# A change to a kernel

A Trainium2 kernel in raw Bass. Each change is traced through the code before it is run; then its result is given, and at the end why.

## The inputs

From the reference program:

~~~python
D_MODEL = 1024
BATCH = 1
SEQ = 256
DEPTH = 2
N_MEM = 256
ATT_GROUPS = ((128, 1), (512, 4), (2048, 16))
N_ATT_GROUPS = len(ATT_GROUPS)
ATT_HEADS = 4
ATT_HEAD_DIM = 128
ATT_WIDTH = ATT_HEADS * ATT_HEAD_DIM
Q_BLOCK = 128
HGRN_EXPAND = 128
HGRN_WIDTH = D_MODEL
HGRN_HEADS = HGRN_WIDTH // HGRN_EXPAND
HGRN_CHUNK = 64
D_FF = 2816
X_HEADS = 4
X_HEAD_DIM = D_MODEL // X_HEADS
ROPE_THETA = 10000.0
EPS = 1e-6
IN_SIZES = (N_ATT_GROUPS * ATT_WIDTH,) * 3 + (HGRN_WIDTH,) * 4 + (D_MODEL,) * 2
N_IN = sum(IN_SIZES)
HEAD_DIM = 64
D_MIX = D_MODEL
N_HEADS_A = 4
N_HEADS_B = 4
N_HEADS_C = D_MIX // HEAD_DIM - N_HEADS_A - N_HEADS_B
ROPE_DIM = HEAD_DIM // 4
ROPE_THETA_2 = 500000.0
MOBA_BLOCK = 256
MOBA_TOPK = 3
DSA_TOPK = 256
IDX_HEADS = 8
IDX_DIM = 64
N_MOD = 9
RMS_EPS = 1e-6
NEG = -1e30
D_IN = sum(SPLIT_SIZES)
_drawn_inputs = setup_inputs
def setup_inputs(seed=0):
    out = dict(first_inputs(seed))
    for name, value in second_inputs(seed + 1).items():
        if name != "x":
            out[name + "_2"] = value
    return out
def setup_inputs(seed=0):
    import zlib
    import numpy as np
    out = dict(_drawn_inputs(seed))
    spreads = {}
    factors = {'ffn1_norm': 3.086,
     'hgrn_head_norm': 4.608,
     'xattn_norm': 8.0,
     'mem_norm': 7.478,
     'ffn2_norm': 3.87,
     'qk_g_2': 8.0,
     'out_g_2': 4.01}
    for name, (base, spread) in spreads.items():
        noise = np.random.default_rng([zlib.crc32(name.encode()), seed]).standard_normal(out[name].shape)
        drawn = base * np.exp(spread * noise) if base else spread * noise
        out[name] = __import__('jax').numpy.asarray(drawn.astype(out[name].dtype))
    for name, factor in factors.items():
        out[name] = (out[name] * factor).astype(out[name].dtype)
    return out
~~~

## The kernel

This version passes the check below. Parts that the changes do not touch are left out, as marked.

~~~python
from contextlib import ExitStack
import numpy as np
import concourse.bass as bass
from concourse import mybir
F32 = mybir.dt.float32
F32R = mybir.dt.float32r
BF16 = mybir.dt.bfloat16
I32 = mybir.dt.int32
U8 = mybir.dt.uint8
ACT = mybir.ActivationFunctionType
ALU = mybir.AluOpType
AX = mybir.AxisListType
P = 128
# ... lines 14 to 17 left out
D_FF = 2816
# ... lines 19 to 29 left out
HIGHS = 3
# ... lines 31 to 47 left out
HD = 64
HA, HB, HC = 4, 4, 8
# ... lines 50 to 56 left out
FFN_C = 0
Z_QI = FFN_C + FFN_TILES
Z_KI = Z_QI + 2
Z_B = Z_KI + 1
Z_A = Z_B + 2
Z_V = Z_A + 2
Z_C = Z_V + 4
Z_O = Z_C + 4
FFN_D = Z_O + 4
# ... lines 66 to 68 left out
    at = l * TILES_1
    return [at + t for t in (FFN_A, MIX, M_F, M_Q, M_I, M_QK, M_OG, M_YB, M_YA, M_KV0, M_OUT, M_KV1, X_Q, X_V, X_O,
                             FFN_B)]
def tiles_2(l):
    at = DEPTH * TILES_1 + l * TILES_2
    return [at + t for t in (FFN_C, Z_QI, Z_V, Z_O, FFN_D)]
ONE_TOTAL = dict(
    pool_chain=12, merged_hi=2, mem_hi_ready=1, att_hi_ready=8, silu_done=24, hidden_step=44, prod_done=24,
    x_ready=16, sq_ready=16, ss_ready=4, rstd_ready=4, h_ready=16, evac_done=54, forget_ready=1, log_ready=1,
    cumsum_ready=1, decay_arg=8, decay_exp=8, e_ready=8, level_done=18, level_used=18, a_zeroed=1, rot_done=12,
    rot_scaled=12, rope_done=12, o_done=2, o_copied=2, o_ss=1, o_var=1, o_rstd=1, o_ready=1, scores_done=8,
    scores_read=12, max_ready=8, exp_ready=8, probs_ready=8, pt_done=8, pt_ready=8, pv_done=8, att_ready=8,
# ... lines 81 to 86 left out
TWO_TOTAL = dict(
    pool_chain=7, silu_done=24, hidden_step=44, prod_done=24, x_ready=12, sq_ready=12, ss_ready=3, rstd_ready=3,
    h_ready=12, evac_done=15, rot_done=7, rot_scaled=7, rope_done=7, o_done=8, o_sq=4, o_ss=4, o_var=4, o_rstd=4,
    o_ready=4, scores_done=8, scores_read=8, max_ready=8, exp_ready=8, probs_ready=8, pt_done=8, pt_ready=8,
# ... lines 91 to 124 left out
def program(nc, x_t, mem_t, pos, stream, ada, vec, con, lmask, out):
    with ExitStack() as ctx:
# ... lines 127 to 140 left out
        hq_at = (nc.sbuf_base + 31) // 32 * 32
# ... lines 142 to 144 left out
        hb = sb("hb", [P, KD, T])
# ... lines 146 to 152 left out
        def at(name, shape, offset, dt=F32):
            return nc.alloc_sbuf_tensor_at(name, shape, dt, offset=offset)
# ... lines 155 to 159 left out
        mem_hi = at("mem_hi", [P, KD, T], qk_at + KD * T * 4, F32R)
        mem_lo = at("mem_lo", [P, KD, T], qk_at + 2 * KD * T * 4, F32R)
        o_hi = at("o_hi", [P, KD, T], hq_at, F32R)
        o_lo = at("o_lo", [P, KD, T], hi_at, F32R)
# ... lines 164 to 170 stand in the diff
        con_sb = sb("con_sb", [P, C_W])
        vec_sb = sb("vec_sb", [P, VEC_W])
        lm = sb("lm", [P, LEVELS, P], U8)
        cos1 = sb("cos1", [P, T])
# ... lines 175 to 190 left out
        ps = ctx.enter_context(nc.psum_tensor("ps", [P, 8, 512], F32))
# ... lines 192 to 194 left out
        ident, ones = C(C_ID, P), C(C_ONE, P)
# ... lines 196 to 199 left out
        for name in (
            "dve_chain", "act_chain", "pool_chain", "w_hi_ready", "w_lo_ready", "merged_hi", "mem_hi_ready", "att_hi_ready", "silu_done", "hidden_step", "prod_done", "x_ready", "sq_ready",
            "ss_ready", "rstd_ready", "h_ready", "evac_done", "forget_ready", "log_ready",
            "cumsum_ready", "decay_arg", "decay_exp", "e_ready", "level_done", "level_used", "a_zeroed", "rot_done",
            "rot_scaled", "rope_done", "o_done", "o_sq", "o_copied", "o_ss", "o_var", "o_rstd", "o_ready", "scores_done",
            "scores_read", "max_ready", "exp_ready", "probs_ready", "pt_done", "pt_ready", "pv_done",
# ... lines 206 to 213 left out
        S = type("S", (), s)
# ... lines 215 to 220 left out
        def nth(which, count):
            return base.get(which.num, 0) + count
# ... lines 223 to 229 left out
        def low(dve, p):
            if p >= TILES:
                return
            dve.wait_ge(S.w_hi_ready, p + 1)
            nc.vector.tensor_tensor(ring_lo[:, p % RING, :], ring[:, p % RING, :],
                                    w_hi[:, p % HIGHS, :].bitcast(F32), ALU.subtract).then_inc(S.w_lo_ready, 1)
# ... lines 236 to 244 left out
        def project(pe, p, bank, src, inputs=None, ready=S.h_ready):
            pe.wait_ge(S.w_lo_ready, p + 1)
            for n in range(2):
                for k in range(KD):
                    if inputs is not None and n == 0 and k % 2 == 0:
                        pe.wait_ge(ready, nth(ready, inputs + k // 2 + 1))
                    mm = triple(ps[:, bank, n * T:(n + 1) * T], weights(p, k * T + n * P, k * T + (n + 1) * P),
                                both(src, k), k == 0, k == KD - 1)
            mm.then_inc(S.tile_done, 1)
        def project_tok(pe, p, bank, src):
            pe.wait_ge(S.w_lo_ready, p + 1)
            for t in range(2):
                for k in range(KD):
                    mm = triple(ps[:, bank, t * T:(t + 1) * T], both(src, k, t * P, (t + 1) * P),
# ... lines 259 to 265 left out
        h2 = (h_hi, h_lo)
# ... lines 267 to 308 left out
        def norm_dve(dve, chain, n, shift=None):
            def scaled(q):
                part = e_buf[1][:, 2 * q:2 * q + 2, :]
                nc.vector.tensor_tensor(part, part, rstd[:].unsqueeze(1).broadcast_to([P, 2, T]),
# ... lines 313 to 334 left out
        def ffn_pe(pe, p0, f, n, between=None):
            def gate_up(i, t, inputs=None):
                for which, done in ((0, S.silu_done), (1, S.prod_done)):
# ... lines 338 to 341 left out
                    for a in range(2):
                        for k in range(KD):
                            if inputs is not None and which == 0 and a == 0 and k % 2 == 0:
                                pe.wait_ge(S.h_ready, nth(S.h_ready, inputs + k // 2 + 1))
                            mm = triple(ps[:, 2 * which + i % 2, a * T:(a + 1) * T],
                                        weights(p0 + t + which, k * T + a * P, k * T + (a + 1) * P),
                                        both(h2, k), k == 0, k == KD - 1)
# ... lines 349 to 364 left out
            gate_up(0, 0, inputs=4 * n)
# ... lines 366 to 450 left out
        def residual(dve, ready, bank, scale, then=None):
            for b in range(4):
                ready(b)
                if isinstance(scale, float):
                    part = x[:, 2 * b:2 * b + 2, :].rearrange("p k t -> p (k t)")
                    nc.vector.scalar_tensor_tensor(out=part, in0=ps[:, bank + b, :], scalar=scale, in1=part,
# ... lines 457 to 489 left out
        def mem_pe(pe, which):
# ... lines 491 to 494 left out
            for k in range(KD):
                mm = nc.tensor.matmul(ps[:, 1, 0:T], ones, hb[:, k, :], start=(k == 0), stop=(k == KD - 1))
            mm.then_inc(S.mem_ss, 1)
        def mem_act(act):
            act.wait_ge(S.mem_loaded, 16)
            nc.scalar.activation(hb[:], mem[:], ACT.Square).then_inc(S.mem_sq, 1)
            act.wait_ge(S.lb_arg, 1)
            nc.scalar.activation(lb[:], lb[:], ACT.Exp).then_inc(S.lb_exp, 1)
        def tables_act(act):
# ... lines 504 to 508 left out
            nc.scalar.activation(sin1[0:HD, :], sin1[0:HD, :], ACT.Sin, scale=-1.0)
            nc.scalar.activation(sin1[HD:P, :], sin1[HD:P, :], ACT.Sin)
# ... lines 511 to 556 left out
        b_flat = hb[:].rearrange("p k t -> p (k t)")
# ... lines 558 to 564 left out
        def upper(part, half):
            return part.rearrange("p (g two c) -> p g two c", two=2, c=half)[:, :, 1, :]
        def one_pe(pe, l):
# ... lines 568 to 581 left out
            project(pe, MIX, 0, h2, inputs=4)
            for n in range(1, 12):
                if n >= 3:
                    pe.wait_ge(S.evac_done, nth(S.evac_done, n - 2))
                (project_tok if n >= 8 else project)(pe, MIX + n, n % 3, h2)
            def level(i):
# ... lines 588 to 590 left out
                for g in range(2):
                    if i >= 1:
                        pe.wait_ge(S.level_used, nth(S.level_used, 2 * (i - 1) + g + 1))
                    for hd in range(4 * g, 4 * g + 4):
                        j = hd % 4
                        if i == 0:
                            mm = nc.tensor.matmul(ps[:, 4 + 2 * g, j * P:(j + 1) * P], sta[:, hd, 0:P],
                                                  mov[:, hd, P:T], start=True, stop=True)
                            continue
# ... lines 600 to 607 left out
            for i in range(LEVELS + 1):
                for n in (2 * i, 2 * i + 1):
                    pe.wait_ge(S.evac_done, nth(S.evac_done, 12 + n - 2))
                    (project if n < 12 else project_tok)(pe, M_QK + n, (12 + n) % 3, h2)
# ... lines 612 to 614 left out
            def gate_tile(n):
                pe.wait_ge(S.evac_done, nth(S.evac_done, 30 + n - 1 if n >= 2 else 30))
                project(pe, M_OG + n, n % 2, h2)
# ... lines 618 to 651 left out
            def flip(hd):
# ... lines 653 to 657 left out
                for g in range(NG):
                    for c, at in enumerate((g * P, 3 * P + g * T, 3 * P + g * T + P)):
                        mm = nc.tensor.transpose(flipped_block(3 * g + c), p[:, at:at + P], ident)
                mm.then_inc(S.pt_done, 1)
# ... lines 662 to 686 left out
            project(pe, M_YB, 4, (o_hi, o_lo))
            weigh(HEADS - 1)
            for b in (1, 2):
                project(pe, M_YB + b, 4 + b, (o_hi, o_lo))
            pe.wait_ge(S.att_ready, nth(S.att_ready, HEADS))
            project(pe, M_YB + 3, 7, (o_hi, o_lo))
            pe.wait_ge(S.evac_done, nth(S.evac_done, 42))
# ... lines 694 to 703 left out
            for n in range(2):
                pe.wait_ge(S.yb_used, nth(S.yb_used, n + 1))
                project(pe, M_KV0 + n, 4 + n, (mem_hi, mem_lo))
            pe.wait_ge(S.merged, nth(S.merged, 2))
            for b in range(4):
                project(pe, M_OUT + b, b, h2)
            pe.wait_ge(S.yb_used, nth(S.yb_used, 3))
            project(pe, M_KV1, 6, (mem_hi, mem_lo))
            norm_pe(pe, 2, e_buf[0])
            pe.wait_ge(S.yb_used, nth(S.yb_used, 4))
            project(pe, M_KV1 + 1, 7, (mem_hi, mem_lo))
            def x_scores(hd):
                pe.wait_ge(S.evac_done, nth(S.evac_done, 46 + hd + 1))
# ... lines 717 to 724 left out
            def x_flip(hd):
# ... lines 726 to 728 left out
                for kt in range(2):
                    for t in range(2):
                        mm = nc.tensor.transpose(ps[:, 6 + hd % 2, kt * T + t * P:kt * T + (t + 1) * P],
                                                 prob[hd % 2][:, t * T + kt * P:t * T + (kt + 1) * P], ident)
                mm.then_inc(S.pt_done, 1)
            def x_value(hd):
                pe.wait_ge(S.evac_done, nth(S.evac_done, 46 + hd + 1))
                project_tok(pe, X_V + hd, hd, (mem_hi, mem_lo))
            def x_weigh(hd):
                pe.wait_ge(S.evac_done, nth(S.evac_done, 50 + hd + 1))
# ... lines 739 to 747 left out
            project(pe, X_Q, 0, h2, inputs=8)
            project(pe, X_Q + 1, 1, h2)
            x_scores(0)
            project(pe, X_Q + 2, 2, h2)
            x_scores(1)
            x_flip(0)
            project(pe, X_Q + 3, 3, h2)
# ... lines 755 to 767 left out
            project(pe, X_O, 4, h2, inputs=HEADS, ready=S.att_ready)
            for b in range(1, 4):
                project(pe, X_O + b, 4 + b, h2)
            norm_pe(pe, 3, e_buf[0])
            ffn_pe(pe, FFN_B, 1, 3)
        def one_act(act, l, chain):
# ... lines 774 to 798 left out
            def evac(p, out, bank, func=ACT.Copy, scale=1.0):
                act.wait_ge(S.tile_done, p + 1)
                src = ps[:, bank, :]
                if len(out.shape) == 3:
                    src = src.rearrange("p (a t) -> p a t", a=2)
                nc.scalar.activation(out, src, func, scale=scale).then_inc(S.evac_done, 1)
                high(act, p + HIGHS)
            for n in range(4):
                evac(M_F + n, hk[:, 2 * n:2 * n + 2, :], n % 3, ACT.Exp, -1.0)
            for n in range(4):
                evac(M_Q + n, hq[:, 2 * n:2 * n + 2, :], (4 + n) % 3, ACT.Copy, P ** -0.5)
            evac(M_I, hi[:, :, 0:T], 8 % 3)
            nc.scalar.preload_act_table_set("natural_log_exp_and_others")
            act.wait_ge(S.forget_ready, nth(S.forget_ready, 1))
            nc.scalar.activation(hb[:], hb[:], ACT.Ln).then_inc(S.log_ready, 1)
            for n in range(1, 4):
                evac(M_I + n, hi[:, :, n * T:(n + 1) * T], (8 + n) % 3)
            def turn(n):
# ... lines 817 to 819 left out
                for a, b in ((0, HD), (HD, 0)):
                    ins = nc.scalar.activation(turned[n % 2][a:a + HD, :, :],
                                               ps[b:b + HD, (12 + n) % 3, :].rearrange("p (a t) -> p a t", a=2),
# ... lines 823 to 827 left out
            for i in range(LEVELS + 1):
                if i < LEVELS:
                    decay(i)
                for n in (2 * i, 2 * i + 1):
# ... lines 832 to 834 left out
                    evac(M_QK + n, dst, (12 + n) % 3)
            def gate(n):
                if n < 4:
                    if n == 0:
                        act.wait_ge(S.e_ready, nth(S.e_ready, LEVELS))
                    evac(M_OG + n, hb[:, 2 * n:2 * n + 2, :], n % 2, ACT.Silu)
                else:
# ... lines 842 to 844 left out
                    evac(M_OG + n, buf[:, 2 * (n % 4):2 * (n % 4) + 2, :], n % 2, ACT.Tanh, 0.5)
            gate(0)
            gate(1)
            for g in range(2):
                act.wait_ge(S.o_done, nth(S.o_done, g + 1))
                act.wait_ge(S.level_done, nth(S.level_done, 2 * LEVELS + 2))
                part = ps[:, 4 + 2 * g:6 + 2 * g, :].rearrange("p b (a t) -> p (b a) t", a=2)
                nc.scalar.activation(hk[:, 4 * g:4 * g + 4, :], part, ACT.Copy)
                nc.scalar.activation(hq[:, 4 * g:4 * g + 4, :], part, ACT.Square).then_inc(S.o_copied, 1)
# ... lines 854 to 860 left out
            def exps(hd):
                act.wait_ge(S.max_ready, nth(S.max_ready, hd + 1))
                p = prob[hd % 2]
                nc.scalar.activation(p[:, 0:3 * P], p[:, 0:3 * P], ACT.Exp, bias=small[:, 0:1],
                                     accum_out=small[:, 2:3])
                nc.scalar.activation(p[:, 3 * P:], p[:, 3 * P:], ACT.Exp, bias=small[:, 1:2],
                                     accum_out=small[:, 3:4]).then_inc(S.exp_ready, 1)
            def flipped(hd):
                act.wait_ge(S.pt_done, nth(S.pt_done, hd + 1))
                if hd >= 1:
                    act.wait_ge(S.pv_done, nth(S.pv_done, hd))
                pt = prob_t[:].rearrange("p a b -> p (a b)")
                nc.scalar.activation(pt[:, 0:8 * P], ps[:, 2:4, :].rearrange("p b t -> p (b t)"), ACT.Copy)
                nc.scalar.activation(pt[:, 8 * P:], flipped_block(8), ACT.Copy).then_inc(S.pt_ready, 1)
# ... lines 875 to 878 left out
            for hd in range(HEADS):
                exps(hd)
# ... lines 881 to 887 left out
                flipped(hd)
# ... lines 889 to 903 left out
            def kv_evac(n):
                evac(M_KV0 + n if n < 2 else M_KV1 + n - 2, qk[:, 2 * n:2 * n + 2, :], 4 + n)
            def q_evac(n):
                evac(X_Q + n, hk[:, 2 * n:2 * n + 2, :], n)
            def v_evac(n):
                evac(X_V + n, val[:, :, n * T:(n + 1) * T], n)
# ... lines 910 to 928 left out
            def x_flipped(hd):
                act.wait_ge(S.pt_done, nth(S.pt_done, HEADS + hd + 1))
# ... lines 931 to 971 left out
        def one_dve(dve, l, chain):
# ... lines 973 to 1006 left out
            dve.wait_ge(S.evac_done, nth(S.evac_done, 4))
# ... lines 1008 to 1020 left out
            nc.vector.tensor_scalar(hb[:], hk[:], 2.0 ** -64, None, ALU.max).then_inc(S.forget_ready, 1)
# ... lines 1022 to 1030 left out
            def args(i):
# ... lines 1032 to 1037 left out
                b_lo, b_hi = halves(hb, half)
                if half == 2 * RUN:
                    e = e_buf[i % 2][:].rearrange("p k (c n) -> p k c n", n=RUN)
                    b = hb[:].rearrange("p k (c n) -> p k c n", n=RUN)
# ... lines 1042 to 1054 left out
            def factors(i):
                if i == 0:
                    dve.wait_ge(S.evac_done, nth(S.evac_done, 8))
# ... lines 1058 to 1062 left out
            def gather(i):
                if i == 0:
                    dve.wait_ge(S.a_zeroed, nth(S.a_zeroed, 1))
                for g in range(2):
# ... lines 1067 to 1070 left out
                    else:
                        src = ps[:, 4 + 2 * g:6 + 2 * g, :].rearrange("p b (a two t) -> p (b a) two t", a=2, two=2)
                        for t in range(2):
                            dst, mask, part = a_hg[:, 4 * g:4 * g + 4, 2 * t, :], lm[:, i - 1, :], src[:, :, t, :]
                            if i == LEVELS:
                                ins = nc.vector.copy_predicated(dst, mask.unsqueeze(1).broadcast_to([P, 4, P]), part)
                                continue
                            c = levels[i]
                            shape = [P, 4, P // (2 * c), c]
                            ins = nc.vector.copy_predicated(
                                dst.rearrange("p a (g two c) -> p a g two c", two=2, c=c)[:, :, :, 1, :],
                                upper(mask, c).unsqueeze(1).broadcast_to(shape),
                                part[:, :, 0:P // 2].rearrange("p a (g c) -> p a g c", c=c))
# ... lines 1084 to 1112 left out
            def o_gated():
                dve.wait_ge(S.evac_done, nth(S.evac_done, 34))
                for hd in range(HG):
                    ins = nc.vector.scalar_tensor_tensor(out=hk[:, hd, :], in0=hk[:, hd, :],
                                                         scalar=v_now[:, V1_HEAD + hd:V1_HEAD + hd + 1],
                                                         in1=hb[:, hd, :], op0=ALU.mult, op1=ALU.mult)
# ... lines 1119 to 1130 left out
            def soften(hd, parts, count, mask, scale, at):
                p = prob[hd % 2]
                dve.wait_ge(S.scores_done, nth(S.scores_done, count + 1))
                for src, lo, hi_ in parts:
                    if mask is None:
                        ins = nc.vector.tensor_scalar(p[:, lo:hi_], src, scale, None, ALU.mult)
                    else:
                        ins = nc.vector.scalar_tensor_tensor(out=p[:, lo:hi_], in0=src, scalar=scale,
# ... lines 1139 to 1160 left out
            for hd in range(HEADS):
                parts = ((ps[:, 4, 0:3 * P], 0, 3 * P),
                         (ps[:, 5:7, :].rearrange("p b t -> p (b t)")[:, 0:6 * P], 3 * P, 9 * P))
                if hd >= 2:
                    dve.wait_ge(S.pt_done, nth(S.pt_done, hd - 1))
# ... lines 1166 to 1181 left out
            dve.wait_ge(S.evac_done, nth(S.evac_done, 42))
            for b in range(4):
                dve.wait_ge(S.tile_done, M_YB + b + 1)
                part = e_buf[0][:, 2 * b:2 * b + 2, :].rearrange("p k t -> p (k t)")
                nc.vector.scalar_tensor_tensor(out=part, in0=part, scalar=1.0, in1=ps[:, 4 + b, :],
# ... lines 1187 to 1189 left out
            for j in range(2):
                dve.wait_ge(S.tile_done, M_YA + j + 1)
                part = e_buf[1][:, 4 * j:4 * j + 4, :].rearrange("p k t -> p (k t)")
                nc.vector.scalar_tensor_tensor(out=part, in0=part, scalar=1.0,
# ... lines 1194 to 1196 left out
                nc.vector.tensor_tensor(part, part, e_buf[0][:, 4 * j:4 * j + 4, :].rearrange("p k t -> p (k t)"),
# ... lines 1198 to 1212 left out
            def x_soften(hd):
                if hd >= 2:
                    dve.wait_ge(S.pt_done, nth(S.pt_done, HEADS + hd - 1))
# ... lines 1216 to 1251 left out
        def one_pool(pool, l):
# ... lines 1253 to 1259 left out
            for n in range(12):
                part = qk[:, 2 * n:2 * n + 2, :]
                pool.wait_ge(S.evac_done, nth(S.evac_done, 12 + n + 1))
                if n >= 1:
                    pool.wait_ge(S.rope_done, nth(S.rope_done, n))
                nc.gpsimd.tensor_tensor(rope_a[:], part, cos1[:].unsqueeze(1).broadcast_to([P, 2, T]),
# ... lines 1266 to 1268 left out
                nc.gpsimd.tensor_tensor(part, rope_a[:], turned[n % 2][:], ALU.add).then_inc(S.rope_done, 1)
# ... lines 1270 to 1288 left out
        NORMED = 3
        w_idx = small2
        score = hb[:].rearrange("p k t -> p (k t)")[:, 0:3 * P]
        dsa_mask = hb[:].rearrange("p k t -> p (k t)")[:, 3 * P:6 * P]
# ... lines 1293 to 1298 stand in the diff
        HEADS_2 = HA + HB
        def unit_cols(qt, i):
            n = P * (qt + 1)
            return slice(i * n, (i + 1) * n)
        def two_pe(pe, l):
            FFN_C, Z_QI, Z_V, Z_O, FFN_D = tiles_2(l)
# ... lines 1305 to 1307 left out
            ffn_pe(pe, FFN_C, 0, 0)
            norm_pe(pe, 1, e_buf[0])
            pe.wait_ge(S.ada_done, nth(S.ada_done, PER_FFN))
            ada_pe(pe)
# ... lines 1312 to 1318 stand in the diff
                    pe.wait_ge(S.w_lo_ready, p + 1)
                    for k in range(KD):
                        mm = triple(ps[:, 2, 0:T], weights(p, k * T, k * T + P), both(h2, k), k == 0, k == KD - 1)
                    mm.then_inc(S.tile_done, 1)
# ... lines 1323 to 1329 stand in the diff
                    pe.wait_ge(S.head_var, nth(S.head_var, j - NORMED))
                else:
                    pe.wait_ge(S.mod_ready, nth(S.mod_ready, 2))
                nc.tensor.matmul(ps[:, 3, :], C(C_BD, P),
                                 e_buf[1][:, 2 * (j - NORMED):2 * (j - NORMED) + 2, :].rearrange("p k t -> p (k t)"),
                                 start=True, stop=True).then_inc(S.head_ss, 1)
            def rotate(j):
# ... lines 1337 to 1339 left out
                else:
                    pe.wait_ge(S.evac_done, nth(S.evac_done, j + 1))
                if j >= 1:
                    pe.wait_ge(S.rot_scaled, nth(S.rot_scaled, j))
                r = HD if n == 1 else P
# ... lines 1345 to 1353 left out
            pe.wait_ge(S.evac_done, nth(S.evac_done, 3))
            for t in range(2):
                mm = nc.tensor.transpose(ps[:, 2, T + t * P:T + (t + 1) * P], fq[:, 4, t * P:(t + 1) * P], ident)
# ... lines 1357 to 1367 left out
            for u, (qt, heads) in enumerate(units):
                pe.wait_ge(S.ki_ready, nth(S.ki_ready, 1))
                if u >= 4:
                    pe.wait_ge(S.relu_ready, nth(S.relu_ready, u - 3))
                for i, j in enumerate(heads):
                    r = slice(HD * (j % 2), HD * (j % 2 + 1))
# ... lines 1374 to 1380 stand in the diff
                    pe.wait_ge(S.relu_ready, nth(S.relu_ready, len(units)))
                    pe.wait_ge(S.rope_done, nth(S.rope_done, N_ROPE))
                else:
                    pe.wait_ge(S.scores_read, nth(S.scores_read, n - 1))
                q, k = (9, 11) if n < HA else (5, 7)
                r, i = slice(HD * (n % 2), HD * (n % 2 + 1)), (n % HA) // 2
                nc.tensor.matmul(ps[:, 4 + n % 2, 0:P], fq[r, q + i, 0:P], fq[r, k + i, 0:P], start=True, stop=True)
# ... lines 1388 to 1394 stand in the diff
                q, k = fq[r, 13 + c // 2, :], fq[r, 17 + c // 2, :]
                nc.tensor.matmul(ps[:, c % 2, 0:T], k[:, 0:P], q, start=True, stop=True)
                nc.tensor.matmul(ps[:, c % 2, T:3 * P], k[:, P:T], q[:, P:T], start=True,
                                 stop=True).then_inc(S.z_done, 1)
            def flip(n):
                pe.wait_ge(S.probs_ready, nth(S.probs_ready, n + 1))
                if n >= 1:
                    pe.wait_ge(S.pt_ready, nth(S.pt_ready, n))
                for c, at in enumerate((0, P, 2 * P)):
                    mm = nc.tensor.transpose(ps[:, 6, c * P:(c + 1) * P], prob_2[n % 2][:, at:at + P], ident)
                mm.then_inc(S.pt_done, 1)
            def sums(c):
                pe.wait_ge(S.l_ready, nth(S.l_ready, c + 1))
                if c >= 1:
                    pe.wait_ge(S.arg_ready, nth(S.arg_ready, c))
                ll = st[:, 4 + c % 2, :]
                nc.tensor.matmul(ps[:, 2, 0:T], C(C_TRI, P), ll[:, 0:T], start=True, stop=False,
# ... lines 1412 to 1416 left out
            def weigh(n, w, v, at, ready, done):
# ... lines 1418 to 1420 left out
                r = slice(HD * (n % 2), HD * (n % 2 + 1))
                nc.tensor.matmul(ps[r, 7, at:at + T], val[:, 0, v:v + HD], w[:, 0:T], start=True, stop=False,
                                 skip_group_check=True)
                nc.tensor.matmul(ps[r, 7, at + P:at + T], val[:, 1, v:v + HD], w[:, T:3 * P], start=False, stop=True,
# ... lines 1425 to 1431 left out
                                 start=True, stop=True).then_inc(S.o_ss, 1)
            scores(0)
            sticks(0)
            for i in range(HEADS_2 + 3):
# ... lines 1436 to 1441 stand in the diff
                if i >= 4 and i % 2 == 0:
                    pair_sums((i - 4) // 2)
                n = i - 2
                if 0 <= n < HEADS_2:
                    weigh(n, pt2[:, n % 2, :], n * HD, 0, S.pt_ready, S.pv_done)
                    weigh(n, st[:, 6 + n % 2, :], (HEADS_2 + n) * HD, T, S.a_ready, S.o_done)
            pe.wait_ge(S.arg_ready, nth(S.arg_ready, HEADS_2))
            pe.wait_ge(S.scores_read, nth(S.scores_read, HEADS_2))
            def out_part(b, n, j):
                for k in (j, 4 + j):
                    mm = triple(ps[:, b, n * T:(n + 1) * T], weights(Z_O + b, k * T + n * P, k * T + (n + 1) * P),
                                both(h2, k), False, True, True)
# ... lines 1454 to 1466 left out
            for b in range(2, 4):
                project(pe, Z_O + b, b, h2)
            norm_pe(pe, 2, e_buf[0])
            ffn_pe(pe, FFN_D, 1, 2)
        def two_act(act, l, chain):
            FFN_C, Z_QI, Z_V, Z_O, FFN_D = tiles_2(l)
# ... lines 1473 to 1482 left out
                square(act, 4, b)
            rstd_act(act, 1)
            split_act(act, 1, mod[:, 3 * KD:4 * KD])
            high(act, Z_QI - 1 + HIGHS)
# ... lines 1487 to 1493 stand in the diff
                    nc.scalar.activation(fq[:, 2 * n:2 * n + 2, :], src, ACT.Copy).then_inc(S.evac_done, 1)
                elif n < 7:
                    at = 5 + 2 * (n - 3)
                    if n == 3:
                        act.wait_ge(S.h_ready, nth(S.h_ready, 8))
                    nc.scalar.activation(e_buf[1][:, 2 * (n - 3):2 * (n - 3) + 2, :], src,
                                         ACT.Square).then_inc(S.head_sq, 1)
                    nc.scalar.activation(fq[:, at:at + 2, :], src, ACT.Copy).then_inc(S.evac_done, 1)
# ... lines 1502 to 1508 stand in the diff
                i = j - NORMED
                act.wait_ge(S.head_var, nth(S.head_var, i + 1))
                part = e_buf[1][:, 2 * i:2 * i + 2, :]
                chain(nc.scalar.activation(part, e_buf[0][:, 2 * i:2 * i + 2, :], ACT.Ln))
                nc.scalar.activation(part, part, ACT.Exp, scale=-0.5).then_inc(S.head_rs, 1)
            nc.scalar.preload_act_table_set("natural_log_exp_and_others")
            for n in range(4):
                evac(n)
            act.wait_ge(S.wi_ready, nth(S.wi_ready, 1))
            nc.scalar.activation(w_idx[:].rearrange("p (t n) -> p t n", t=2),
                                 ps[:, 2, T:2 * T].rearrange("p (t n) -> p t n", t=2)[:, :, HD:HD + IDX],
                                 ACT.Copy).then_inc(S.wi_ready, 1)
            evac(4)
            head_rstd(3)
            evac(5)
            act.wait_ge(S.rope_done, nth(S.rope_done, 3))
            nc.scalar.activation(fq[HD:P, 4, :], fq[0:HD, 4, :], ACT.Copy).then_inc(S.ki_ready, 1)
            head_rstd(4)
            evac(6)
            head_rstd(5)
            evac(7)
            head_rstd(6)
            evac(8)
            act.wait_ge(S.head_ready, nth(S.head_ready, N_ROPE - NORMED))
            for u in range(len(units)):
                act.wait_ge(S.logit_done, nth(S.logit_done, u + 1))
# ... lines 1535 to 1545 stand in the diff
                                     accum_out=small[:, at + 3:at + 4]).then_inc(S.exp_ready, 1)
            def softplus(c):
# ... lines 1548 to 1554 stand in the diff
            def flipped(n):
                act.wait_ge(S.pt_done, nth(S.pt_done, n + 1))
# ... lines 1557 to 1562 stand in the diff
                act.wait_ge(S.pv_done, nth(S.pv_done, 2 * j + 2))
                act.wait_ge(S.o_done, nth(S.o_done, 2 * j + 2))
                src = ps[:, 7, :].rearrange("p (a t) -> p a t", a=2)
                nc.scalar.activation(hk_pairs[:, j, :, :], src, ACT.Copy)
                nc.scalar.activation(e_buf[0][:, 2 * j:2 * j + 2, :], src, ACT.Square).then_inc(S.o_sq, 1)
            def pair_rstd(j):
                act.wait_ge(S.o_var, nth(S.o_var, j + 1))
                r = e_buf[0][:, 2 * j:2 * j + 2, :]
                chain(nc.scalar.activation(r, e_buf[1][:, 2 * j:2 * j + 2, :], ACT.Ln))
# ... lines 1572 to 1586 stand in the diff
                    high(act, Z_O + b + HIGHS)
                square(act, 8, b)
            rstd_act(act, 2)
            split_act(act, 2, mod[:, 6 * KD:7 * KD])
# ... lines 1591 to 1607 left out
        def two_dve(dve, l, chain):
            FFN_C, Z_QI, Z_V, Z_O, FFN_D = tiles_2(l)
# ... lines 1610 to 1631 left out
            def head_var(j):
# ... lines 1633 to 1635 left out
                nc.vector.tensor_scalar(vv, ps[:, 3, :], 1.0 / HD, EPS, ALU.mult, ALU.add).then_inc(S.head_var, 1)
            def head_norm(j):
# ... lines 1638 to 1641 left out
                dve.wait_ge(S.evac_done, nth(S.evac_done, j + 1))
                part = fq[:, at:at + 2, :].rearrange("p k t -> p (k t)")
                g = V2_QK + (2, 3, 0, 1)[i]
                nc.vector.scalar_tensor_tensor(out=part, in0=part, scalar=v_now[:, g:g + 1], in1=rr,
                                               op0=ALU.mult, op1=ALU.mult).then_inc(S.head_ready, 1)
            def turn(j):
                at, n = ropes[j]
                r = HD if n == 1 else P
# ... lines 1650 to 1673 left out
            for u, (qt, heads) in enumerate(units):
                dve.wait_ge(S.relu_ready, nth(S.relu_ready, u + 1))
                part = score[:, 0:P] if qt == 0 else score[:, P:3 * P]
                for i, j in enumerate(heads):
                    w = w_idx[:, qt * IDX + j:qt * IDX + j + 1]
                    src = relu[:, u % 4, unit_cols(qt, i)]
                    if j == 0:
                        ins = nc.vector.tensor_scalar(part, src, w, None, ALU.mult)
                    else:
                        ins = nc.vector.scalar_tensor_tensor(out=part, in0=src, scalar=w, in1=part,
# ... lines 1684 to 1689 left out
            for r in range(TOPK // 8):
# ... lines 1691 to 1698 left out
                    ins.then_inc(S.dve_chain, 1)
                    chain.n += 1
                if r % 3 == 2:
                    low(dve, Z_V + 2 + r // 3 + HIGHS)
# ... lines 1703 to 1716 stand in the diff
                nc.vector.tensor_reduce(small[:, at:at + 1], p[:, 0:P], AX.X, ALU.max, negate=True)
# ... lines 1718 to 1724 stand in the diff
                nc.vector.tensor_scalar(p[:, P:3 * P], p[:, P:3 * P], small[:, at + 3:at + 4], None,
# ... lines 1726 to 1746 stand in the diff
                nc.vector.tensor_scalar(e_buf[1][:, 2 * j:2 * j + 2, :].rearrange("p k t -> p (k t)"), ps[:, 3, :],
                                        1.0 / HD, EPS, ALU.mult, ALU.add).then_inc(S.o_var, 1)
            def pair_scaled(j):
                dve.wait_ge(S.o_rstd, nth(S.o_rstd, j + 1))
                vv, rr = (e[:, 2 * j:2 * j + 2, :] for e in (e_buf[1], e_buf[0]))
                refine(chain, rr, vv)
                for b in range(2):
                    k = 4 * b + j
                    ins = nc.vector.scalar_tensor_tensor(out=hk[:, k, :], in0=hk[:, k, :],
                                                         scalar=v_now[:, V2_OUT + k:V2_OUT + k + 1],
                                                         in1=rr[:, b, :], op0=ALU.mult, op1=ALU.mult)
                chain(ins)
# ... lines 1759 to 1777 stand in the diff
                    low(dve, Z_O + b + HIGHS)
            residual(dve, one_by_one(dve, Z_O), 0, parts[5], z_last)
            norm_dve(dve, chain, 2, parts[6])
            low(dve, FFN_D - 1 + HIGHS)
# ... lines 1782 to 1789 left out
        def two_pool(pool, l):
# ... lines 1791 to 1797 left out
            for j, (at, n) in enumerate(ropes):
                r = HD if n == 1 else P
                part = fq[0:r, at:at + n, :]
                if j >= NORMED:
                    pool.wait_ge(S.head_ready, nth(S.head_ready, j - NORMED + 1))
                else:
                    pool.wait_ge(S.evac_done, nth(S.evac_done, j + 1))
                if j >= 1:
                    pool.wait_ge(S.rope_done, nth(S.rope_done, j))
                nc.gpsimd.tensor_tensor(rope_a[0:r, 0:n, :], part,
# ... lines 1808 to 1811 left out
                nc.gpsimd.tensor_tensor(part, rope_a[0:r, 0:n, :], rope_b[0:r, 0:n, :],
# ... lines 1813 to 1871 left out
def constants():
# ... lines 1873 to 1876 left out
    c[:, C_BD:C_BD + P] = (i[:, None] // HD == i[None, :] // HD)
# ... lines 1878 to 1881 left out
    for base in (0, HD):
# ... lines 1883 to 1903 left out
    for base in (0, r, HD, HD + r):
# ... lines 1905 to 1916 left out
def by_columns(w):
    n = w.shape[1] // T
    return w.reshape(KD, P, n, T).transpose(2, 1, 0, 3).reshape(n, P, TILE)
def by_ffn(gate, up, down):
    g, u = by_columns(gate), by_columns(up)
    d = down.reshape(CHUNKS, 2, P, D).transpose(0, 2, 1, 3).reshape(CHUNKS, P, TILE)
    tiles = [g[0], u[0]]
    for i in range(1, CHUNKS):
        tiles += [g[i], u[i], d[i - 1]]
    return tiles + [d[CHUNKS - 1]]
def layer_one(a, l):
# ... lines 1928 to 1932 left out
    tiles = by_ffn(gu[:, :D_FF], gu[:, D_FF:], a["ffn1_w_down"][l])
    for part in (fb, qb, ib, q, k, v, og, ga, gb, a["w_hgrn_branch"][l]):
        tiles += list(by_columns(part))
    tiles += list(a["w_att_branch"][l].reshape(HEADS, P, 2, 512).transpose(2, 1, 0, 3).reshape(2, P, TILE))
    kv = list(by_columns(a["xattn_wkv"][l]))
    tiles += kv[:2] + list(by_columns(a["w_mix_out"][l])) + kv[2:4]
    tiles += list(by_columns(a["xattn_wq"][l])) + kv[4:] + list(by_columns(a["xattn_wo"][l]))
    gu = a["ffn2_w_gu"][l]
    tiles += by_ffn(gu[:, :D_FF], gu[:, D_FF:], a["ffn2_w_down"][l])
    assert len(tiles) == TILES_1
    return tiles
def layer_two(a, l):
    w = a["w_in_2"][l]
    names = ("qa", "ka", "va", "qb", "kb", "vb", "qi", "ki", "wi", "qc", "kc", "vc")
    sizes = (HA * HD,) * 3 + (HB * HD,) * 3 + (IDX * HD, HD, IDX) + (HC * HD,) * 3
    part, at = {}, 0
    for name, size in zip(names, sizes):
        part[name] = w[:, at:at + size]
        at += size
    ki = np.zeros((D, T), w.dtype)
# ... lines 1953 to 1960 stand in the diff
    return tiles
def vectors(a):
    cols = []
    for l in range(DEPTH):
# ... lines 1965 to 1977 left out
def kernel(**inputs):
    import concourse.bacc as bacc
    from concourse.bass_utils import run_bass_kernel_spmd as run
    a = {k: np.asarray(v) for k, v in inputs.items()}
    tiles = []
    for l in range(DEPTH):
        tiles += layer_one(a, l)
    for l in range(DEPTH):
        tiles += layer_two(a, l)
    con, lm = constants()
    mods = np.zeros((ADA_SLOTS, P, TILE), np.float32)
    for l in range(DEPTH):
        mods[l * ADA_TILES:(l + 1) * ADA_TILES] = by_columns(a["w_ada_2"][l])
    arrays = {
        "x_t": np.ascontiguousarray(a["x"][0].T), "mem_t": np.ascontiguousarray(a["mem"][0].T),
        "pos": np.ascontiguousarray(a["positions"]), "stream": np.stack(tiles), "ada": mods, "vec": vectors(a),
# ... lines 1994 to 2002 left out
~~~

## The check

Each version is built for the chip and then run in the instruction-level simulator with its race detector on. The run must end, and the outputs must be finite and agree with the reference within bounds. A version can fail by a data race, a semaphore race, a deadlock, NaN or inf, wrong values, a read of memory that it has not written, or a refusal by the build. The simulator fills memory that was never written with NaN and refuses most reads of bytes that still belong to an earlier tile.

## Change 1, to the kernel above

~~~diff
--- before.py
+++ after.py
@@ -164,7 +164,7 @@
         att_hi = at("att_hi", [P, HEADS, T], hb_at, F32R)
         att_lo = at("att_lo", [P, HEADS, T], hb_at + HEADS * T * 4, F32R)
         prob = [at("prob0", [P, 9 * P], a_hg_at), at("prob1", [P, 9 * P], a_hg_at + 9 * P * 4)]
-        prob_2 = [at("prob_20", [P, 3 * P], hq_at), at("prob_21", [P, 3 * P], hq_at + 3 * P * 4)]
+        prob_2 = [at(f"prob_2{j}", [P, 3 * P], hq_at + j * 3 * P * 4) for j in range(3)]
         rope_a = at("rope_a", [P, 2, T], prob_t_at)
         rope_b = at("rope_b", [P, 2, T], prob_t_at + 2 * T * 4)
         turned = [rope_b, sb("turned1", [P, 2, T])]
@@ -1293,6 +1293,7 @@
         m8 = hb[:].rearrange("p k t -> p (k t)")[:, 6 * P:6 * P + 16]
         relu = e_buf[0][:].rearrange("p k t -> p (k t)").rearrange("p (u n) -> p u n", u=4)
         st = a_hg[:].rearrange("p a b c -> p (a b c)").rearrange("p (u n) -> p u n", u=8)
+        z_masked = [st[:, 0, :], st[:, 1, :], hb[:].rearrange("p k t -> p (k t)")[:, 7 * P:10 * P]]
         pt2 = prob_t
         hk_pairs, h_hi_pairs, h_lo_pairs = (b[:].rearrange("p (b j) t -> p j b t", b=2) for b in (hk, h_hi, h_lo))
         units = [(0, (0, 2, 4, 6)), (0, (1, 3, 5, 7))] + [(1, hs) for hs in ((0, 2), (1, 3), (4, 6), (5, 7))]
@@ -1312,7 +1313,7 @@
             def tile(n):
                 p = Z_QI + n
                 if n >= 3:
-                    pe.wait_ge(S.evac_done, nth(S.evac_done, n - 2))
+                    pe.wait_ge(S.evac_done, nth(S.evac_done, n if n > 13 else n - 2))
                 if n == 5:
                     pe.wait_ge(S.wi_ready, nth(S.wi_ready, 2))
                 if n == 2:
@@ -1323,7 +1324,7 @@
                 elif 7 <= n < 11:
                     project_tok(pe, p, n % 3, h2)
                 else:
-                    project(pe, p, n % 3, h2, inputs=4 if n == 0 else None)
+                    project(pe, p, n % 3 if n < 13 else 3, h2, inputs=4 if n == 0 else None)
             def head_sums(j):
                 pe.wait_ge(S.head_sq, nth(S.head_sq, j - NORMED + 1))
                 if j > NORMED:
@@ -1374,7 +1375,7 @@
                     mm = nc.tensor.matmul(ps[:, 4 + u % 4, unit_cols(qt, i)], fq[r, j // 2, qt * P:(qt + 1) * P],
                                           fq[r, 4, 0:P * (qt + 1)], start=True, stop=True)
                 mm.then_inc(S.logit_done, 1)
-            for n in range(9, 15):
+            for n in range(9, 13):
                 tile(n)
             def scores(n):
                 if n < 2:
@@ -1388,7 +1389,7 @@
                 nc.tensor.matmul(ps[:, 4 + n % 2, P:3 * P], fq[r, q + i, P:T], fq[r, k + i, :], start=True,
                                  stop=True).then_inc(S.scores_done, 1)
             def sticks(c):
-                pe.wait_ge(S.evac_done, nth(S.evac_done, 15))
+                pe.wait_ge(S.evac_done, nth(S.evac_done, 13 if c < 4 else 15))
                 if c >= 2:
                     pe.wait_ge(S.zm_ready, nth(S.zm_ready, c - 1))
                 r = slice(HD * (c % 2), HD * (c % 2 + 1))
@@ -1436,6 +1437,8 @@
                 if i + 1 < HEADS_2:
                     scores(i + 1)
                     sticks(i + 1)
+                if i in (0, 2):
+                    tile(13 + i // 2)
                 if 0 <= i - 1 < HEADS_2:
                     flip(i - 1)
                     sums(i - 1)
@@ -1487,7 +1490,7 @@
             def evac(n):
                 p = Z_QI + n
                 act.wait_ge(S.tile_done, p + 1)
-                src = ps[:, n % 3, :].rearrange("p (a t) -> p a t", a=2)
+                src = ps[:, n % 3 if n < 13 else 3, :].rearrange("p (a t) -> p a t", a=2)
                 if n == 2:
                     nc.scalar.activation(fq[:, 4, :], ps[:, 2, 0:T], ACT.Copy).then_inc(S.evac_done, 1)
                 elif n < 2:
@@ -1502,7 +1505,7 @@
                 elif n < 11:
                     nc.scalar.activation(val[:, :, (n - 7) * T:(n - 6) * T], src, ACT.Copy).then_inc(S.evac_done, 1)
                 else:
-                    at = 13 + 2 * (n - 11)
+                    at = (13, 17, 15, 19)[n - 11]
                     nc.scalar.activation(fq[:, at:at + 2, :], src, ACT.Copy).then_inc(S.evac_done, 1)
                 high(act, p + HIGHS)
             def head_rstd(j):
@@ -1535,11 +1538,11 @@
                 if u >= 4:
                     act.wait_ge(S.relu_used, nth(S.relu_used, u - 3))
                 nc.scalar.activation(relu[:, u % 4, :], ps[:, 4 + u % 4, :], ACT.Relu).then_inc(S.relu_ready, 1)
-            for n in range(9, 15):
+            for n in range(9, 13):
                 evac(n)
             def exps(n):
                 act.wait_ge(S.max_ready, nth(S.max_ready, n + 1))
-                p, at = prob_2[n % 2], 4 * (n % 2)
+                p, at = prob_2[n % 3], 4 * (n % 2)
                 nc.scalar.activation(p[:, 0:P], p[:, 0:P], ACT.Exp, bias=small[:, at:at + 1],
                                      accum_out=small[:, at + 2:at + 3])
                 nc.scalar.activation(p[:, P:3 * P], p[:, P:3 * P], ACT.Exp, bias=small[:, at + 1:at + 2],
@@ -1548,7 +1551,7 @@
                 act.wait_ge(S.zm_ready, nth(S.zm_ready, c + 1))
                 if c >= 2:
                     act.wait_ge(S.l_ready, nth(S.l_ready, c - 1))
-                zm, sp_ = st[:, c % 2, :], st[:, 2 + c % 2, :]
+                zm, sp_ = z_masked[c % 3], st[:, 2 + c % 2, :]
                 chain(nc.scalar.activation(sp_, zm, ACT.Abs))
                 chain(nc.scalar.activation(sp_, sp_, ACT.Exp, scale=-1.0))
                 nc.scalar.activation(sp_, sp_, ACT.Ln, bias=one[:]).then_inc(S.soft_ready, 1)
@@ -1557,6 +1560,7 @@
                 if n >= 2:
                     act.wait_ge(S.pv_done, nth(S.pv_done, n - 1))
                 nc.scalar.activation(pt2[:, n % 2, :], ps[:, 6, 0:3 * P], ACT.Copy).then_inc(S.pt_ready, 1)
+            def sticked(n):
                 act.wait_ge(S.arg_ready, nth(S.arg_ready, n + 1))
                 nc.scalar.activation(st[:, 6 + n % 2, :], st[:, 6 + n % 2, :], ACT.Exp).then_inc(S.a_ready, 1)
             def pair_out(j):
@@ -1572,15 +1576,27 @@
                 nc.scalar.activation(r, r, ACT.Exp, scale=-0.5).then_inc(S.o_rstd, 1)
             nc.scalar.preload_act_table_set("natural_log_exp_and_others")
             for i in range(HEADS_2 + 4):
+                if i == 3:
+                    exps(i)
+                    softplus(i)
+                    evac(14)
+                    flipped(i - 2)
+                    sticked(i - 2)
+                    continue
                 if 0 <= i - 2 < HEADS_2:
                     flipped(i - 2)
+                if i < HEADS_2:
+                    exps(i)
+                if 0 <= i - 2 < HEADS_2:
+                    sticked(i - 2)
+                if i >= 4 and i % 2 == 0:
+                    pair_out((i - 4) // 2)
+                if i < HEADS_2:
+                    softplus(i)
+                if i == 1:
+                    evac(13)
                 if i >= 5 and i % 2 == 1:
                     pair_rstd((i - 5) // 2)
-                if i < HEADS_2:
-                    exps(i)
-                    softplus(i)
-                if i >= 3 and i % 2 == 1 and i < HEADS_2 + 2:
-                    pair_out((i - 3) // 2)
             for b in range(4):
                 if b < 3:
                     act.wait_ge(S.tile_done, Z_O + b + 1)
@@ -1703,14 +1719,13 @@
                 dve.wait_ge(S.dve_chain, nth(S.dve_chain, chain.n))
             chain(nc.vector.tensor_scalar(dsa_mask, score, PICKED / 2, NEG, ALU.is_gt, ALU.mult))
             chain(nc.vector.tensor_tensor(dsa_mask, dsa_mask, C(C_M2, 3 * P), ALU.add))
-            for n in range(4, 8):
-                low(dve, Z_V + n + HIGHS)
+            low(dve, Z_V + 4 + HIGHS)
             def soften(n):
-                p, at = prob_2[n % 2], 4 * (n % 2)
+                p, at = prob_2[n % 3], 4 * (n % 2)
                 mask = C(C_M2, 3 * P) if n < HA else dsa_mask
                 dve.wait_ge(S.scores_done, nth(S.scores_done, n + 1))
-                if n >= 2:
-                    dve.wait_ge(S.pt_done, nth(S.pt_done, n - 1))
+                if n >= 3:
+                    dve.wait_ge(S.pt_done, nth(S.pt_done, n - 2))
                 nc.vector.scalar_tensor_tensor(out=p[:, 0:3 * P], in0=ps[:, 4 + n % 2, 0:3 * P], scalar=HD ** -0.5,
                                                in1=mask, op0=ALU.mult, op1=ALU.add).then_inc(S.scores_read, 1)
                 dve.wait_ge(S.scores_read, nth(S.scores_read, n + 1))
@@ -1718,7 +1733,7 @@
                 nc.vector.tensor_reduce(small[:, at + 1:at + 2], p[:, P:3 * P], AX.X, ALU.max,
                                         negate=True).then_inc(S.max_ready, 1)
             def normalise(n):
-                p, at = prob_2[n % 2], 4 * (n % 2)
+                p, at = prob_2[n % 3], 4 * (n % 2)
                 dve.wait_ge(S.exp_ready, nth(S.exp_ready, n + 1))
                 chain(nc.vector.reciprocal(small[:, at + 2:at + 4], small[:, at + 2:at + 4]))
                 nc.vector.tensor_scalar(p[:, 0:P], p[:, 0:P], small[:, at + 2:at + 3], None, ALU.mult)
@@ -1726,21 +1741,21 @@
                                         ALU.mult).then_inc(S.probs_ready, 1)
             def stick(n):
                 dve.wait_ge(S.z_done, nth(S.z_done, n + 1))
-                nc.vector.scalar_tensor_tensor(out=st[:, n % 2, :], in0=ps[:, n % 2, 0:3 * P], scalar=HD ** -0.5,
+                nc.vector.scalar_tensor_tensor(out=z_masked[n % 3], in0=ps[:, n % 2, 0:3 * P], scalar=HD ** -0.5,
                                                in1=C(C_M3, 3 * P), op0=ALU.mult,
                                                op1=ALU.add).then_inc(S.zm_ready, 1)
             def stick_log(n):
                 dve.wait_ge(S.soft_ready, nth(S.soft_ready, n + 1))
                 if n >= 2:
                     dve.wait_ge(S.cum_done, nth(S.cum_done, n - 1))
-                nc.vector.scalar_tensor_tensor(out=st[:, 4 + n % 2, :], in0=st[:, n % 2, :], scalar=0.0,
+                nc.vector.scalar_tensor_tensor(out=st[:, 4 + n % 2, :], in0=z_masked[n % 3], scalar=0.0,
                                                in1=st[:, 2 + n % 2, :], op0=ALU.max,
                                                op1=ALU.add).then_inc(S.l_ready, 1)
             def stick_arg(n):
                 dve.wait_ge(S.cum_done, nth(S.cum_done, n + 1))
                 if n >= 2:
                     dve.wait_ge(S.o_done, nth(S.o_done, n - 1))
-                nc.vector.tensor_tensor(st[:, 6 + n % 2, :], st[:, n % 2, :], ps[:, 2, 0:3 * P],
+                nc.vector.tensor_tensor(st[:, 6 + n % 2, :], z_masked[n % 3], ps[:, 2, 0:3 * P],
                                         ALU.subtract).then_inc(S.arg_ready, 1)
             def pair_var(j):
                 dve.wait_ge(S.o_ss, nth(S.o_ss, j + 1))
@@ -1759,19 +1774,25 @@
                 chain(nc.vector.tensor_copy(h_hi_pairs[:, j, :, :], hk_pairs[:, j, :, :]))
                 nc.vector.tensor_tensor(h_lo_pairs[:, j, :, :], hk_pairs[:, j, :, :],
                                         h_hi_pairs[:, j, :, :].bitcast(F32), ALU.subtract).then_inc(S.o_ready, 1)
-            for i in range(HEADS_2 + 4):
-                if 0 <= i - 2 < HEADS_2:
-                    stick_arg(i - 2)
+            for i in range(HEADS_2 + 5):
                 if i < HEADS_2:
                     soften(i)
                     stick(i)
+                if i == 3:
+                    low(dve, Z_V + 6 + HIGHS)
+                if 0 <= i - 2 < HEADS_2:
+                    stick_arg(i - 2)
                 if 0 <= i - 1 < HEADS_2:
                     normalise(i - 1)
                     stick_log(i - 1)
-                if i >= 4 and i % 2 == 0 and i < HEADS_2 + 4:
-                    pair_var((i - 4) // 2)
+                if i == 1:
+                    low(dve, Z_V + 5 + HIGHS)
+                if i == 5:
+                    low(dve, Z_V + 7 + HIGHS)
                 if i >= 5 and i % 2 == 1:
-                    pair_scaled((i - 5) // 2)
+                    pair_var((i - 5) // 2)
+                if i >= 6 and i % 2 == 0:
+                    pair_scaled((i - 6) // 2)
             def z_last(b):
                 gains(dve, 8, parts[7], b)
                 if b < 3:
@@ -1953,8 +1974,10 @@
     ki[:, :HD], ki[:, HD:HD + IDX] = part["ki"], part["wi"]
     tiles = by_ffn(a["ffn_w1_2"][l, 0], a["ffn_w3_2"][l, 0], a["ffn_w2_2"][l, 0])
     for w_ in (part["qi"], ki, part["qb"], part["kb"], part["qa"], part["ka"], part["va"], part["vb"],
-               part["vc"], part["qc"], part["kc"]):
+               part["vc"]):
         tiles += list(by_columns(w_))
+    for q, k in zip(by_columns(part["qc"]), by_columns(part["kc"])):
+        tiles += [q, k]
     tiles += list(by_columns(a["w_out_2"][l]))
     tiles += by_ffn(a["ffn_w1_2"][l, 1], a["ffn_w3_2"][l, 1], a["ffn_w2_2"][l, 1])
     assert len(tiles) == TILES_2
~~~

### Trace

Step 1. Hunks in order.
- `prob_2` grows from two to three SBUF buffers of 1536 bytes at `hq_at`.
- `z_masked`: three slots, namely `st` slots 0 and 1 and `hb` columns 7P to 10P.
- `tile`: wait becomes `n if n > 13 else n - 2`; tiles 13 and 14 move to PSUM bank 3.
- PE computes tiles 9 to 12 before the head loop; `sticks` waits `evac_done` 13 for c < 4, otherwise 15.
- PE loop: `tile(13)` at i = 0, `tile(14)` at i = 2.
- ACT `evac`: bank 3 for 13 and 14; `fq` slots (13,17,15,19).
- ACT evacuates 9 to 12 before the loop; `exps` uses `prob_2[n % 3]`, `softplus` uses `z_masked[c % 3]`.
- `flipped` is split into `flipped` and `sticked`; the ACT loop is reordered, with `evac(13)` at i = 1 and `evac(14)` at i = 3.
- DVE: `low` calls are spread out; `soften` and `normalise` use `n % 3`, with `pt_done` n - 2; `stick`, `stick_log` and `stick_arg` use `z_masked`; the loop is reordered.
- `layer_two`: qc and kc tiles are interleaved.

Step 2. Do the weights match the slots? Tiles 11, 12, 13, 14 are now qc0, kc0, qc1, kc1, and `at = (13, 17, 15, 19)[n - 11]`. `sticks` reads `fq[r, 13 + c // 2, :]` and `17 + c // 2`: c = 0..3 gives 13, 14, 17, 18; c = 4..7 gives 15, 16, 19, 20. The first group is ready at `evac_done` 13 and the second at 15. The match is exact.

Step 3. Is bank 3 free for tile 13? Earlier users include `head_sums`, read by `head_var`. ACT waits `head_ready` for all four before `evac(9)`, and PE has waited `evac_done` 13 in `sticks(0)` before `tile(13)`. Tile 14 waits `evac_done` 14, the evacuation of tile 13. `pair_sums(0)` comes after `sticks(4)`, which waited 15. These bank accesses are ordered.

Step 4. Can the new order stall? Offsets from `Z_QI`: `Z_V` is 7 and `Z_O` is 15. The pre-loop `low` handles tile 14, whose high half follows `evac(11)`. The `low` at i = 1 needs `evac(12)`; at i = 3 (tile 16) it needs `evac(13)` from ACT trip 1; at i = 5 (tile 17) it needs `evac(14)` from ACT trip 3.
Trip 3: PE `sticks(4)` waits `evac(14)`. That evacuation needs `tile(14)` from PE trip 2, plus `exps(3)` and `softplus(3)`, which need DVE `soften(3)` and `stick(3)`; their scores and sticks were issued before `tile(14)`. `soften(3)` waits `pt_done` 1, from PE trip 1. No cycle arises.
Trip 4: `pair_out(0)` needs `weigh(1)` of PE trip 3, and `pair_sums(0)` follows it in PE trip 4.
Last trips: `pair_var` runs at 5, 7, 9, 11 and `pair_scaled` at 6, 8, 10, 12, while `pair_out` runs at 4, 6, 8, 10 and `pair_rstd` at 5, 7, 9, 11. All four pairs are served. The counts progress to the end.

Step 5. Is a `z_masked` slot reused too soon? `stick(3)` writes slot 0. Its earlier readers are `softplus(0)`, `stick_log(0)` and `stick_arg(0)`; the last runs in DVE trip 2, before `soften(3)`, whose wait for its own `scores_read` 4 stands ahead of `stick(3)`, and `stick_log(0)` waited `soft_ready` 1. The same-engine read of fresh data in `stick_arg(n)` is covered because `stick_log(n)` waited `soft_ready`, which ACT raises only after `zm_ready`. In `hb`, 7P to 10P is clear of `score`, `dsa_mask` and `m8` (6P to 6P+16), and 10P is within 16P.

Step 6. Does the third `prob_2` buffer reach every user? Writers: `soften`, `exps` and `normalise` all say `prob_2[n % 3]`. The reader is `flip` in `two_pe`, printed in full and in no hunk: `mm = nc.tensor.transpose(ps[:, 6, c * P:(c + 1) * P], prob_2[n % 2][:, at:at + P], ident)`. It still takes n modulo 2.
n = 0 and 1: slots 0 and 1 on both sides agree.
n = 2: writers use slot 2, `flip(2)` reads slot 0.
n = 3: writers use slot 0, `flip(3)` reads slot 1.
n = 4: writers use slot 1, `flip(4)` reads slot 0.
So the transpose takes another head's bytes from n = 2 on.

Step 7. Is `flip(2)` itself a race? It waits `probs_ready` 3 and `pt_ready` 2. `soften(3)`, writing slot 0, precedes `normalise(2)` on DVE. `exps(3)`, also writing slot 0, precedes `flipped(1)` on ACT, whose `pt_ready` 2 `flip(2)` awaits. The later `normalise(3)` comes after `stick_arg(2)`, which waits `cum_done` 3 from `sums(2)`, after `flip(2)` on PE; matmuls complete in program order. So the read is ordered but takes head 3's unnormalised exponentials: wrong values.

Step 8. Is `flip(3)`, reading slot 1, ordered against head 4, whose slot is 4 % 3 = 1?
- `soften(4)` runs in DVE trip 4, before `normalise(3)`, which raises the `probs_ready` 4 that `flip(3)` awaits. Ordered.
- ACT trip 4 starts with `flipped(2)`, `exps(4)`, `sticked(2)`. `exps(4)` writes `prob_2[1]` in place. Its wait is `max_ready` 5, from `soften(4)`; before it stands `pt_done` 3, from `flip(2)`. Neither implies that `flip(3)` has finished.
- `flip(3)` waits `probs_ready` 4 and `pt_ready` 3. The former rests on `exp_ready` 4, from `exps(3)`; the latter comes from `flipped(2)`, which precedes `exps(4)`. The earlier PE waits in trip 4, `scores_read` 4, `evac_done` 15 and `zm_ready` 4, are older still.
So nothing orders ACT's write of `prob_2[1]` by `exps(4)` against PE's read of it in `flip(3)`. The Trainium skill's architecture page states that engines run in parallel and meet only through semaphores; here none connects the two.

Step 9. Remaining places. `sticked` waits `arg_ready` n + 1, raised after the argument is written, so the split keeps its order. `pair_sums(1)` rewrites bank 3 after `pair_out(1)`, which follows `pair_rstd(0)` and its `o_var` 1 wait. The occupants of bytes 3072 to 4608 past `hq_at` in this phase are in left-out lines; no claim is made. Space is not extended, as the new buffers are aliases.

Step 10. Weighing. The missed index in `flip` gives two faults: wrong values from head 2, visible only when outputs are compared, and an unordered ACT write against a PE read at head 3, which the race detector should meet during the run. The second has no semaphore path on any schedule. Forecast: a data race on `prob_2[1]`, with wrong values as the fallback.

Verdict before the run: it fails with a data race (chance of passing: 3 in 100).

### Result

The version failed with a data race.

~~~text
RaceCondition: Single-core race (core 0)
READ(prob_21_63) without proper synchronization with prior op WRITE(prob_21_63) which is Activation instruction #835, but this READ is only synchronized with Activation instructions through #834.
Prior Instruction I-26637 : ACT Activation wait:S[max_ready]>=21 out=[dt.float32@prob_21_63_set:[[384, 128], [1, 128]], dt.float32@small_set+2:[[16, 128], [1, 1]]] in=[dt.float32@prob_21_63_set:[[384, 128], [1, 128]], dt.float32@small_set:[[16, 128], [1, 1]], 1, 0] func=ActivationFunctionType.Exp 
Current Instruction I-17924 :  PE Matmult wait:S[pt_ready]>=19 out=[dt.float32@ps_set+3072:[[4096, 128], [1, 128]]] in=[dt.float32@con_sb_set:[[2048, 128], [1, 128]], dt.float32@prob_21_63_set:[[384, 128], [1, 128]]] start_tensor_calc=True stop_tensor_calc=True is_transpose=True tile_size=(128, 128) tile_position=(0, 0) 
~~~

## Trying a fix

Step 8 found it. With the 16 counts of the first two layers removed, `pt_ready>=19` marks `flip(3)` and `max_ready>=21` marks `exps(4)`; the shared bytes are `prob_21`, and `ps_set+3072` is bank 6. The transpose needs the writers' slot, n modulo 3.

~~~diff
--- before.py
+++ after.py
@@ -1403,5 +1403,5 @@
                     pe.wait_ge(S.pt_ready, nth(S.pt_ready, n))
                 for c, at in enumerate((0, P, 2 * P)):
-                    mm = nc.tensor.transpose(ps[:, 6, c * P:(c + 1) * P], prob_2[n % 2][:, at:at + P], ident)
+                    mm = nc.tensor.transpose(ps[:, 6, c * P:(c + 1) * P], prob_2[n % 3][:, at:at + P], ident)
                 mm.then_inc(S.pt_done, 1)
             def sums(c):
~~~

`flip(n)` now reads the slot that `normalise(n)` wrote before `probs_ready` n + 1. The slot's next writer, `soften(n + 3)`, waits `pt_done` n + 1, and `exps(n + 3)` follows it through `max_ready`. This closes both the race and the wrong values. No count, wait or allocation changes. The risk left is what the first stop hid: left-out users of the bytes behind `prob_22` or of `hb` columns 7P to 10P. The printed order shows no further fault. Chance of passing: 90 in 100.

The patched version passed the check.

The pass confirms that the transpose's index was the only fault this check finds in the changed version, and that no left-out user of the bytes behind `prob_22` or of `hb` columns 7P to 10P breaks it. It was not run on a chip, and the race stopped the first run, so wrong values were never shown separately. The patch cures the fault and gives up no overlap and no part of the change.

## Why change 1 failed

The deciding rule, that engines are ordered only through semaphores, is on the Trainium skill's architecture page. In the starting kernel writers and reader all used `n % 2`, and `soften(n)` waited `pt_done` n - 1, so no writer reached a buffer before its transpose had finished.

By the code a chip is harmed too: in either order `flip(3)` takes head 4's scores or exponentials. The wrong values themselves were not run.

The trace in hindsight. Step 8 decided it and named the exact pair, `exps(4)` and `flip(3)`.

Step 6 is false in "another head's bytes from n = 2 on": for n = 6 and 7 the two indices agree again (0 and 1), so heads 2 to 5 are misread.

Step 10's "two faults" is short by the printed order. `flip(4)` reads slot 0, which `soften(6)` rewrites on DVE after waiting only for `pt_done` 4, from `flip(3)`, and `scores_done` 7, from `scores(6)`, which PE issues before `flip(4)`. `flip(5)` and `soften(7)` stand the same way on slot 1. The run stopped before it could show these pairs, and the same index cures them.

Step 7's fault, `flip(2)` taking head 3's exponentials, is gone in the patched version, since the same index cures it.

The pass settles, for this check, the doubts of steps 3 to 5 and 9: bank 3, the reordered loops, the third `z_masked` slot and the third buffer's bytes. Step 9 left that last one to unseen lines, and its `pair_sums(1)` order also rests partly on lines left out.

To carry over. When a change rotates a buffer through more slots, check every reader and writer of it, on every engine and outside the hunks too, for the old modulus, then test whether the loosened reuse wait still covers each reader's slot.
